# A change to a kernel

A Trainium2 kernel in Tile. Each change is traced through the code before it is run; then its result is given, and at the end why.

## The inputs

From the reference program:

~~~python
D_MODEL = 4096
BATCH = 1
SEQ = 256
DEPTH = 1
D_MIX = D_MODEL
RWKV_W = D_MIX // 2
CONV_W = D_MIX - RWKV_W
HEAD_SIZE = 64
N_HEADS = RWKV_W // HEAD_SIZE
LORA_W = 96
LORA_A = 96
CONV_K = 31
NORM_EPS = 1e-6
LN_EPS = 1e-5
GN_EPS = 1e-5 * HEAD_SIZE
SHIFT_COLS = 3 * RWKV_W + LORA_W + LORA_A
IN_COLS = SHIFT_COLS + RWKV_W + 2 * CONV_W + CONV_W
kernel_name = "hybrid_rwkv7_conformer_parallel"
_first_inputs = setup_inputs
_narrow_inputs = setup_inputs
~~~

The reference program's inputs, by name, type and shape:

~~~text
x: float32 [1, 256, 4096]
norm_pre_g: float32 [4096]
w_in: float32 [4096, 14528]
mu_shift: float32 [6336]
w0: float32 [2048]
w_lora_up: float32 [96, 2048]
a0: float32 [2048]
a_lora_up: float32 [96, 2048]
k_k: float32 [2048]
k_a: float32 [2048]
r_k: float32 [32, 64]
lnx_g: float32 [2048]
lnx_b: float32 [2048]
conv_w: float32 [31, 2048]
conv_b: float32 [2048]
cln_g: float32 [2048]
cln_b: float32 [2048]
w_pw2: float32 [2048, 2048]
b_pw2: float32 [2048]
w_out: float32 [4096, 4096]
norm_post_g: float32 [4096]
~~~

## The kernel

This version passes the check below. Parts that the changes do not touch are left out, as marked.

~~~python
from contextlib import ExitStack
import numpy as np
import concourse.bass as bass
import concourse.tile as tile
from concourse import mybir
from concourse._compat import with_exitstack
F32 = mybir.dt.float32
F32R = mybir.dt.float32r
AF = mybir.ActivationFunctionType
ALU = mybir.AluOpType
AX = mybir.AxisListType
PSUM = bass.MemoryType.PSUM
DRAM = bass.MemoryType.DRAM
P = 128
T = 256
D = 4096
W = 2048
NK = D // P
LORA = 96
CK = 31
CH = 32
NCH = T // CH
BN = 512
KC = 2
COL = dict(r=0, k=2048, v=4096, low=6144, g=6336, gv=8384, gg=10432, gc=12480)
PT = 2
RL0 = (BN + 2 * LORA) // 2
WARM = 8
SLACK = 0.0
CREDIT = 1500.0
HI_LEAD, LO_LEAD = 4, 3
APART = 4
X_EVERY = 8
MANUAL = {mybir.EngineType.PE, mybir.EngineType.DVE, mybir.EngineType.Activation}
DECAY = float(np.exp(-0.5))
PV = {}
_o = 0
for _n, _w in (("mu", 48), ("w0", 16), ("a0", 16), ("k_k", 16), ("k_a", 16),
               ("r_k", 16), ("lnx_g", 16), ("lnx_b", 16), ("conv_b", 16), ("cln_g", 16),
               ("cln_b", 16), ("conv_w", 16 * CK)):
    PV[_n] = (_o, _o + _w)
    _o += _w
PV_N = _o
CS = {}
_o = 0
for _n, _w in (("ident", 128), ("mask", 128), ("mean", 128), ("rst", NCH * (CH + 1)),
               ("bones", 128), ("eye", 16 * CH)):
    CS[_n] = (_o, _o + _w)
    _o += _w
CS_N = _o
def constants():
    c = np.zeros((P, CS_N), np.float32)
    p = np.arange(P)
    a, b = CS["ident"]
    c[:, a:b] = np.eye(P)
    a, b = CS["mask"]
    s = (p % CH)[:, None]
    j = np.arange(CH)[None, :]
    c[:, a:b] = np.concatenate([j >= s, j > s, j > s, j >= s], axis=1)
    a, b = CS["bones"]
    c[:, a:b] = (p[:, None] // 64) == (p[None, :] // 64)
    a, b = CS["mean"]
    c[:, a:b] = 1.0 / W
    a, b = CS["rst"]
    c[:, a:b] = (np.arange(NCH * (CH + 1)) % (CH + 1) != 0)[None, :]
    a, b = CS["eye"]
    l = np.arange(16)[None, :, None] % 8
    k = np.arange(CH)[None, None, :]
    c[:, a:b] = (k == 4 * l + (p // 32)[:, None, None]).reshape(P, 16 * CH)
    return c
class Meter:
    def __init__(self, eng, cost):
        self.eng = eng
        self.cost = cost
        self.ns = 0.0
    def __getattr__(self, name):
        f = getattr(self.eng, name)
        def g(*args, **kw):
            self.ns += self.cost(name, args, kw)
            return f(*args, **kw)
        return g
def _free(ap):
    n = 1
    for d in ap.shape[1:]:
        n *= d
    return n
def dve_cost(name, args, kw):
    n = _free(kw["in_"] if "in_" in kw else (kw["out"] if "out" in kw else args[0]))
    if name == "reciprocal":
        return 6.3 * n + 70
    if name in ("memset", "tensor_copy"):
        return 0.53 * n + 70
    if name == "scalar_tensor_tensor":
        return 1.04 * n + 130
    return 1.04 * n + 70
_table = [None]
def act_cost(name, args, kw):
    t = kw["func"]
    ns = 0.0
    if t not in (AF.Copy, AF.Identity, AF.Square) and t != _table[0]:
        _table[0] = t
        ns = 1290.0
    ap = sum(not isinstance(kw.get(k, 1.0), float) for k in ("scale", "bias"))
    return 0.84 * _free(kw["out"]) + 90 + 93 * ap + ns
def pe_cost(name, args, kw):
    n = _free(args[0])
    if name == "transpose":
        return 55.0
    if args[1].dtype == F32R:
        return 0.417 * n + 3.0
    return max(1.69 * n, 80.0) if args[1].shape[0] == P else 45.0
class Side:
    def __init__(self, meters, turn):
        self.turn = turn
        self.lanes = {}
        self.meters = meters
        self.base = [-1e9] * len(meters)
    def add(self, lane, gen):
        self.lanes.setdefault(lane, []).append(gen)
    def one(self, lane):
        q = self.lanes.get(lane)
        while q:
            r = next(q[0], "end")
            if r == "end":
                q.pop(0)
                continue
            return r
        return "wait"
    def step(self):
        self.turn()
        pe = self.meters[-1].ns
        for i, m in enumerate(self.meters[:-1]):
            self.base[i] = max(self.base[i], pe - m.ns - CREDIT)
        room = lambda: all(m.ns + b < pe + SLACK for m, b in zip(self.meters[:-1], self.base))
        lanes = sorted(self.lanes)
        while lanes and room():
            lanes = [l for l in lanes if room() and self.one(l) == 0]
    def drain(self, cond):
        while cond():
            self.turn()
            if all([self.one(l) == "wait" for l in sorted(self.lanes)]):
                assert not cond()
    def busy(self):
        return any(self.lanes.values())
@with_exitstack
def hybrid(ctx: ExitStack, tc, a, out):
# ... lines 147 to 149 left out
    vec = Meter(nc.vector, dve_cost)
    pe = Meter(nc.tensor, pe_cost)
    one = ctx.enter_context(tc.tile_pool(name="one", bufs=1))
    wp = ctx.enter_context(tc.tile_pool(name="wp", bufs=3))
    xp = ctx.enter_context(tc.tile_pool(name="xp", bufs=1))
    cvp = ctx.enter_context(tc.tile_pool(name="cvp", bufs=1))
    ptp = ctx.enter_context(tc.tile_pool(name="ptp", bufs=2))
    dr = ctx.enter_context(tc.tile_pool(name="dr", bufs=1, space=DRAM))
    ps_acc = ctx.enter_context(tc.tile_pool(name="ps_acc", bufs=4, space=PSUM))
    ps_tp = ctx.enter_context(tc.tile_pool(name="ps_tp", bufs=2, space=PSUM))
    ps_ch = ctx.enter_context(tc.tile_pool(name="ps_ch", bufs=1, space=PSUM))
    c_dr = dr.tile([4, P, 2, 512], F32, name="c_dr")
    y_dr = dr.tile([8, P, 512], F32, name="y_dr")
    sgc_dr = dr.tile([4, P, 1024], F32, name="sgc_dr")
    rec_dr = dr.tile([2, NCH, P, 4, 4, P], F32, name="rec_dr")
    bv_dr = dr.tile([8, P, 512], F32, name="bv_dr")
    n_dr = dr.tile([8, 4, 8, CH, CH], F32, name="n_dr")
    x_dr = dr.tile([8, 4, 8, CH, CH], F32, name="x_dr")
    cst = one.tile([P, CS["bones"][0]], F32, name="cst")
    pv = one.tile([P, PV_N], F32, name="pv")
    mlow = one.tile([LORA, 2], F32, name="mlow")
    def cs(n):
        return cst[:, CS[n][0]:CS[n][1]]
    def par(n, i):
        return pv[:, PV[n][0] + i:PV[n][0] + i + 1]
    omu = one.tile([P, 48], F32, name="omu")
    oka = one.tile([P, 16], F32, name="oka")
    omlow = one.tile([LORA, 2], F32, name="omlow")
    eps = one.tile([P, 3], F32, name="eps")
    rstd = one.tile([P, 2], F32, name="rstd")
    ss2 = one.tile([P, 2, D // BN], F32, name="ss2")
    lowh = one.tile([LORA, 2, T], F32R, name="lowh")
    lowl = one.tile([LORA, 2, T], F32R, name="lowl")
    bones = one.tile([P, P], F32R, name="bones")
    csum = one.tile([P, T], F32, name="csum")
    ident = cs("ident")
    def load_params():
        nc.sync.dma_start(out=cst, in_=a["cst"][:, 0:CS["bones"][0]])
        rw["bones"] = rw["pool"].tile([P, P], F32, name="c_sq", bufs=1)
        nc.sync.dma_start(out=rw["bones"], in_=a["cst"][:, CS["bones"][0]:CS["bones"][1]])
        nc.sync.dma_start(out=pv, in_=a["pv"])
        nc.sync.dma_start(out=mlow, in_=a["mlow"])
    def derive_params():
        hi_of(bones, rw["bones"])
        mu0, mu1 = PV["mu"]
        vec.tensor_scalar(out=omu, in0=pv[:, mu0:mu1], scalar1=-1.0, scalar2=1.0, op0=ALU.mult, op1=ALU.add)
        k0, k1 = PV["k_a"]
        vec.tensor_scalar(out=oka, in0=pv[:, k0:k1], scalar1=-1.0, scalar2=1.0, op0=ALU.mult, op1=ALU.add)
        vec.tensor_scalar(out=omlow, in0=mlow, scalar1=-1.0, scalar2=1.0, op0=ALU.mult, op1=ALU.add)
    def turn():
        tpn[0] -= tpf[0]
        tpf[0] = 0
    side = Side((vec, sca, pe), turn)
    st = {}
    rw = {}
# ... lines 205 to 207 left out
    def tp_get(shape):
        tpn[0] += 1
        return ps_tp.tile(shape, F32, name="tp")
    def tp_put():
        tpf[0] += 1
    ptn = [0]
    def pt_get(shape):
        ptn[0] += 1
        return ptp.tile(shape, F32, name="pt")
    def pt_put():
        ptn[0] -= 1
    def pt_wait():
        while ptn[0] >= PT:
            yield "wait"
    def tp_wait():
        while tpn[0] >= 2:
            yield "wait"
    def hi_of(hi, src):
        act(out=hi, in_=src, func=AF.Copy)
    def lo_of(lo, src, hi):
        vec.tensor_tensor(out=lo, in0=src, in1=hi.bitcast(F32), op=ALU.subtract)
    xT_v = a["xT"].rearrange("(kt p) t -> p kt t", p=P)
    xk_v = a["x"].rearrange("(tt p) d -> p tt d", p=P)
    XTAG = ["c_ar", "c_q", "c_bkt", "c_uv"]
    def x_load(i):
        if i < 4:
            st["xc"] = rw["pool"].tile([P, 4, T + 1], F32, name=XTAG[i], bufs=1)
        elif i % 2 == 0:
            st["xc"] = rw["pool"].tile([P, 8, T + 1], F32, name="c_st", bufs=2)
# ... lines 237 to 248 left out
    def x_hi(kt):
        act(out=st["lh"][:, kt, :], in_=st["xr", kt // 4][:, kt % 4, 0:T], func=AF.Identity, scale=st["xr", kt // 4][:, kt % 4, T:T + 1])
    def x_lo(kt):
        vec.scalar_tensor_tensor(out=st["ll"][:, kt, :], in0=st["xr", kt // 4][:, kt % 4, 0:T], scalar=st["xr", kt // 4][:, kt % 4, T:T + 1],
                                 in1=st["lh"][:, kt, :].bitcast(F32), op0=ALU.mult, op1=ALU.subtract)
    def x_rows(i):
        t = rw["pool"].tile([P, D // 4], F32, name=("c_y", "t_bk")[i % 2], bufs=1)
        nc.sync.dma_start(out=t, in_=xk_v[:, i // 4, (i % 4) * (D // 4):(i % 4 + 1) * (D // 4)])
        st["xs", i] = t
    def x_sq(i):
        t = st["xs", i]
        act(out=t, in_=t, func=AF.Square, accum_out=ss2[:, i // 4, i % 4:i % 4 + 1])
    def job_rstd():
        s1 = one.tile([P, 2], F32, name="s1")
        vec.tensor_reduce(out=s1, in_=ss2[:, :, 0:4], axis=AX.X, op=ALU.add)
        yield
        act(out=s1, in_=s1, func=AF.Sqrt, scale=1.0 / D, bias=eps[:, 0:1])
        yield
        vec.reciprocal(out=rstd, in_=s1)
        st["rstd"] = True
        yield
    def job_low(pl):
        lowT = rw["pool"].tile([LORA, 2, T], F32, name="t_0", bufs=1)
# ... lines 272 to 291 left out
        yield
        rw["low"] = True
    MUO = dict(r=0, k=16, v=32)
    def transposes(tp, src, half):
        for q in range(2):
            for tt in range(2):
                c0 = (half * 2 + q) * P
                pe.transpose(tp[:, q, tt * P:(tt + 1) * P], src[:, tt, c0:c0 + P], ident)
    def job_shift(kind, g, pt):
        rp = rw["pool"]
        for half in range(2):
            u = 2 * g + half
            while u >= 2 and not rw.get(("prepd", u - 2)):
                yield "wait"
            dst = rp.tile([P, 2 * T], F32, name="s_" + kind, bufs=2)
# ... lines 307 to 312 left out
            for q in range(2):
                act(out=dv[:, q, :], in_=tp[:, q, :], func=AF.Identity, scale=omu[:, m + q:m + q + 1])
            yield
            for q in range(2):
                vec.scalar_tensor_tensor(out=dv[:, q, 1:], in0=tp[:, q, 0:T - 1], scalar=par("mu", m + q),
                                         in1=dv[:, q, 1:], op0=ALU.mult, op1=ALU.add)
            tp_put()
# ... lines 320 to 323 left out
    HS = [slice(0, 64), slice(64, 128)]
    BS = [slice(0, 32), slice(64, 96)]
    KS = [slice(32, 64), slice(96, 128)]
    VR = (BS, KS)
    UR = (KS, BS)
    DIAG = ((0, 0), (1, 1), (1, 0), (0, 1))
    C1 = CH + 1
    def e2(x):
        return x.rearrange("p (g e) t -> p g e t", e=2)
    def c3(x):
        return x[:, 0:512].rearrange("p (c t) -> p c t", t=CH)
    def hold(t):
        vec.memset(t, 0.0)
    def crossed(out, in_):
        nc.gpsimd.dma_start(out=out[HS[0]], in_=in_[HS[0]])
        for q in range(2):
            nc.gpsimd.dma_start(out=out[HS[1], q * T:(q + 1) * T], in_=in_[HS[1], (1 - q) * T:(2 - q) * T])
    def head_sums(src, tag):
        rp = rw["pool"]
        hi = rp.tile([P, 512], F32R, name="t_1", bufs=1)
        hi_of(hi, src)
        yield
        lo = rp.tile([P, 512], F32R, name=tag, bufs=1)
# ... lines 347 to 350 left out
        sums = tp_get([P, 512])
        pe.matmul(sums, bones, hi, start=True, stop=False)
        pe.matmul(sums, bones, lo, start=False, stop=True)
        yield
        return sums
    def job_prep(u):
        rp = rw["pool"]
        lw = rp.tile([LORA, 2, T], F32, name="t_bk", bufs=1)
# ... lines 359 to 364 left out
        lwh = rp.tile([LORA, 2, T], F32R, name="t_0", bufs=1)
        lwl = rp.tile([LORA, 2, T], F32R, name="t_1", bufs=1)
# ... lines 367 to 370 left out
        sw = rp.tile([P, 16, C1], F32, name="t_sw", bufs=1)
        vec.memset(sw[:, :, 0:1], 0.0)
        av = rp.tile([P, 512], F32, name="t_a", bufs=1)
        for i in range(2):
            yield from tp_wait()
            z = tp_get([P, 2, T])
            for q in range(2):
                qc = slice(q * P, (q + 1) * P)
                pe.matmul(z[:, q, :], lwh[:, i, qc], lowh[:, i, :], start=True, stop=False)
                pe.matmul(z[:, q, :], lwh[:, i, qc], lowl[:, i, :], start=False, stop=False)
# ... lines 381 to 390 left out
        pi_ = rp.tile([P, 16, C1], F32, name="t_pi", bufs=1)
        for q in range(2):
            vec.tensor_tensor_scan(out=pi_[:, q * 8:(q + 1) * 8, :].rearrange("p c t -> p (c t)"),
                                   data0=cs("rst"),
                                   data1=sw[:, q * 8:(q + 1) * 8, :].rearrange("p c t -> p (c t)"),
                                   initial=0.0, op0=ALU.mult, op1=ALU.add)
            yield 0
        while not all((k, u) in rw for k in "krv"):
            yield "wait"
        ks, rs, vs = (rw[(k, u)] for k in "krv")
        ksv = ks.rearrange("p (q t) -> p q t", q=2)
        rsv = rs.rearrange("p (q t) -> p q t", q=2)
        t0 = rp.tile([P, 512], F32, name="t_0", bufs=1)
        t0v = t0.rearrange("p (q t) -> p q t", q=2)
        for q in range(2):
            act(out=t0v[:, q, :], in_=ksv[:, q, :], func=AF.Square, scale=par("k_k", u * 2 + q))
        yield
        pt_ = rp.tile([P, 16, C1], F32, name="t_sw", bufs=1)
        act(out=pt_, in_=pi_, func=AF.Exp, scale=-DECAY)
        yield
        act(out=pi_, in_=pi_, func=AF.Exp, scale=DECAY)
        sp = yield from head_sums(t0, "t_bk")
        t1 = rp.tile([P, 512], F32, name="t_1", bufs=1)
        act(out=t1, in_=sp, func=AF.Sqrt)
        tp_put()
        yield
        vec.tensor_scalar(out=t1, in0=t1, scalar1=1e-12, scalar2=None, op0=ALU.max)
        for q in range(4):
            vec.reciprocal(out=t1[:, q * P:(q + 1) * P], in_=t1[:, q * P:(q + 1) * P])
            yield 0
        kkn = rp.tile([P, 512], F32, name="t_0", bufs=1)
        for q in range(2):
            vec.scalar_tensor_tensor(out=kkn[:, q * T:(q + 1) * T], in0=ksv[:, q, :], scalar=par("k_k", u * 2 + q),
                                     in1=t1[:, q * T:(q + 1) * T], op0=ALU.mult, op1=ALU.mult)
            yield 0
        qd, un = u // 4, u % 4
        if un == 0:
            rw["quad", qd] = dict(pc=rp.tile([P, 4, 16], F32, name="c_pc", bufs=2))
        pc = rw["quad", qd]["pc"][:, un]
        ar = rp.tile([P, 16, 64], F32, name="c_ar", bufs=1)
        qs = rp.tile([P, 2, NCH, 64], F32, name="c_q", bufs=1)
        bkt = rp.tile([P, NCH, 2, 64], F32, name="c_bkt", bufs=1)
        uv = rp.tile([P, NCH, 2, 64], F32, name="c_uv", bufs=1)
        bk = rp.tile([P, NCH, 2, 64], F32, name="t_bk", bufs=1)
        ar4 = ar.rearrange("p (g e) (x t) -> p g (e x) t", e=2, x=2)
        bk8 = bk.rearrange("p (g e) q (x t) -> p g (e q x) t", e=2, x=2)
        vec.tensor_tensor(out=ar4[:, :, 1:3], in0=e2(c3(kkn)), in1=e2(pt_[:, :, 0:CH]), op=ALU.mult)
        yield 0
        kh = rp.tile([P, 512], F32, name="t_1", bufs=1)
        for q in range(2):
            act(out=kh[:, q * T:(q + 1) * T], in_=av[:, q * T:(q + 1) * T], func=AF.Identity,
                scale=par("k_a", u * 2 + q), bias=oka[:, u * 2 + q:u * 2 + q + 1])
        vec.tensor_tensor(out=ar4[:, :, 0::3], in0=e2(c3(rs)), in1=e2(pt_[:, :, 1:C1]), op=ALU.mult)
        yield 0
        for q in range(2):
            nc.gpsimd.dma_start(out=rec_dr[qd, :, :, un, 0, q * 64:q * 64 + 64].rearrange("c p x -> p c x"), in_=ar[:, q * 8:q * 8 + 8, :])
        vec.tensor_tensor(out=kkn, in0=kkn, in1=av, op=ALU.mult)
        yield 0
        for q in range(2):
            qc = slice(q * 8, q * 8 + 8)
            vec.tensor_tensor(out=bk8[:, :, 2 * q + 1:2 * q + 5:3], in0=e2(c3(kkn)[:, qc]), in1=e2(pi_[:, qc, 1:C1]), op=ALU.mult)
        yield
        vec.tensor_tensor(out=kh, in0=kh, in1=ks, op=ALU.mult)
        yield 0
        for q in range(2):
            qc = slice(q * 8, q * 8 + 8)
            vec.tensor_tensor(out=bk8[:, :, 2 * q:2 * q + 6:5], in0=e2(c3(kh)[:, qc]), in1=e2(pi_[:, qc, 1:C1]), op=ALU.mult)
        yield 0
        vec.tensor_copy(out=pc, in_=pt_[:, :, CH])
        yield
        bq = rp.tile([P, 512], F32, name="t_0", bufs=1)
        while tpn[0] > 0:
            yield "wait"
        qp = [tp_get([P, NCH, 64]) for _ in range(2)]
        for c in range(NCH):
            for q, h in DIAG:
                pe.matmul(qp[h][HS[q], c, :], bk[HS[h], c, q, :], ar[HS[h], q * 8 + c, :], start=True, stop=True)
        for q in range(2):
            vec.scalar_tensor_tensor(out=bq[:, q * T:(q + 1) * T], in0=rsv[:, q, :], scalar=par("r_k", u * 2 + q),
                                     in1=kh[:, q * T:(q + 1) * T], op0=ALU.mult, op1=ALU.mult)
        yield
        for h in range(2):
            vec.tensor_tensor(out=e2(qs[:, h]), in0=e2(qp[h]),
                              in1=cs("mask").rearrange("p (e j) -> p e j", e=2).unsqueeze(1).broadcast_to([P, 4, 2, 64]), op=ALU.mult)
            tp_put()
            yield 0
        for y in range(4):
            x = y % 2
            nc.gpsimd.dma_start(out=n_dr[u, y].rearrange("(h g) k j -> k h g j", h=2),
                                in_=qs[y * CH:(y + 1) * CH, :, 1 - x::2, x * CH:(x + 1) * CH])
        rw[("n", u)] = True
        for h in range(2):
            nc.gpsimd.dma_start(out=rec_dr[qd, :, :, un, 1, h * 64:h * 64 + 64].rearrange("c p x -> p c x"), in_=qs[:, h])
        bp = yield from head_sums(bq, "t_sw")
        bv = rp.tile([P, 512], F32, name="c_bv", bufs=1)
        vec.tensor_tensor(out=bv, in0=bp, in1=vs[:, 0:512], op=ALU.mult)
        crossed(bv_dr[u], bv)
        tp_put()
        yield
        for b in range(2):
            yield from tp_wait()
            t = tp_get([P, 4, P])
            for i in range(4):
                pe.transpose(t[:, i, :], bk[:, 4 * b + i].rearrange("p q x -> p (q x)"), ident)
            yield
            act(out=bkt[:, 4 * b:4 * b + 4], in_=t.rearrange("p c (h x) -> p c h x", h=2), func=AF.Copy)
            tp_put()
        for q in range(2):
            act(out=bk[:, 0:4, q, :].rearrange("p g (e t) -> p g e t", e=2), in_=e2(c3(vs)[:, q * 8:q * 8 + 8]), func=AF.Copy)
        yield
        yield from tp_wait()
        t = tp_get([P, 4, P])
        for i in range(4):
            pe.transpose(t[:, i, :], bk[:, i].rearrange("p q x -> p (q x)"), ident)
        yield
        for e in range(2):
            act(out=uv[:, e::2], in_=t.rearrange("p c (h x) -> p c h x", h=2), func=AF.Copy)
        tp_put()
        for i, t in ((2, bkt), (3, uv)):
            nc.gpsimd.dma_start(out=rec_dr[qd, :, :, un, i].rearrange("c p x -> p c x"), in_=t.rearrange("p c h x -> p c (h x)"))
        rw[("prepd", u)] = True
        yield
    def job_inv(pr):
        rp = rw["pool"]
        while ("n", 2 * pr + 1) not in rw or (pr > 1 and not rw.get(("done", pr // 2 - 1))):
            yield "wait"
        xi = rp.tile([P, 2, 8, CH], F32, name="t_x", bufs=1)
# ... lines 518 to 521 left out
        nt = rp.tile([P, 2, CH, CH], F32, name="c_y", bufs=1)
# ... lines 523 to 529 left out
        for k in range(CH - 1):
            l, m = k // 4 + 1, CH - 1 - k
            tm = rp.tile([P, 2, 8, CH], F32, name="c_sq", bufs=1)
            vec.tensor_tensor(out=tm[:, :, 0:l, 0:m], in0=xi[:, :, 0:l, k:k + 1].broadcast_to([P, 2, l, m]),
                              in1=nt[:, :, k:k + 1, k + 1:].broadcast_to([P, 2, l, m]), op=ALU.mult)
            yield 0
            vec.tensor_tensor(out=xi[:, :, 0:l, k + 1:], in0=xi[:, :, 0:l, k + 1:], in1=tm[:, :, 0:l, 0:m], op=ALU.subtract)
# ... lines 537 to 543 left out
        if pr % 2 == 0:
            quad["x"] = rp.tile([P, 4, 8, CH], F32, name="c_x", bufs=1)
        xt = quad["x"][:, pr % 2 * 2:pr % 2 * 2 + 2]
        for y in range(4):
            for un in range(2):
                for h in range(2):
                    nc.gpsimd.dma_start(out=xt[y * CH:(y + 1) * CH, un, h * 4:h * 4 + 4],
                                        in_=x_dr[2 * pr + un, y ^ (2 * h), h * 4:h * 4 + 4].rearrange("g i j -> i g j"))
        for _ in range(15):
# ... lines 553 to 555 left out
    def job_chain(qd):
# ... lines 557 to 559 left out
        d = rw.pop(("quad", qd))
        pc, xt = d["pc"], d["xt"]
        ys = rp.tile([P, 4, 4, 2, 64], F32, name="c_y", bufs=1)
        S = pz = ry = None
        RX, RD = slice(0, 64), slice(64, 128)
        UN = range(4)
        recs = {}
        def fetch(c, half):
            if c < NCH:
                if half == 0:
                    recs[c] = rp.tile([P, 4, 4, 2, 64], F32, name="c_st", bufs=2)
                un = slice(2 * half, 2 * half + 2)
                hold(recs[c][:, 2 * half, 0, 0, 0:1])
                nc.gpsimd.dma_start(out=recs[c][:, un].rearrange("p n i h x -> p (n i h x)"), in_=rec_dr[qd, c, :, un].rearrange("p n i x -> p (n i x)"))
        def swap(x):
            return x.rearrange("p b n x -> p n b x")
        def outputs(c):
            for rows in (slice(0, P),) if c % 2 == 0 else KS:
                vec.tensor_tensor(out=ys[rows, c // 2], in0=swap(pz[rows, :, :, RX]), in1=ry[rows], op=ALU.add)
        for _ in range(8):
            yield
        for half in range(2):
            fetch(0, half)
            yield
            yield
        for _ in range(5):
            yield
        for c in range(NCH):
            vr, ur = VR[c % 2], UR[c % 2]
            ar, qs, bkt, uv = (recs[c][:, :, i] for i in range(4))
            if c > 0:
                outputs(c - 1)
                Sn = rp.tile([P, 4, 2, 64], F32, name="c_s", bufs=2)
                dec = pc[:, :, c - 1::8].unsqueeze(3).broadcast_to([P, 4, 2, 64])
                if S is None:
                    vec.tensor_tensor(out=Sn, in0=swap(pz[:, :, :, RD]), in1=dec, op=ALU.mult)
                else:
                    vec.tensor_tensor(out=Sn, in0=swap(pz[:, :, :, RD]), in1=S, op=ALU.add)
                    vec.tensor_tensor(out=Sn, in0=Sn, in1=dec, op=ALU.mult)
                S = Sn
                yield
                fetch(c + 1, 0)
                yield
                fetch(c + 1, 1)
            else:
                fetch(1, 0)
            pz = ps_ch.tile([P, 2, 4, P], F32, name="pz")
            for n in UN:
                for q, h in DIAG:
                    pe.matmul(pz[HS[q ^ h], h, n, RX], qs[vr[q], n, h, :], uv[vr[q], n, h, :], start=n == 0, stop=S is None and n == 3)
            for n in UN if S is not None else ():
                for q, h in DIAG:
                    pe.matmul(pz[HS[q ^ h], h, n, RX], ar[HS[h], n, q, :], S[HS[h], n, q, :], start=False, stop=n == 3)
            if c == 0:
                fetch(1, 1)
            yield
            ry = rp.tile([P, 4, 2, 64], F32, name="t_x", bufs=1)
            act(out=ry, in_=swap(pz[:, :, :, RX]), func=AF.Copy)
            yield
            for n in UN:
                for q, h in DIAG:
                    pe.matmul(pz[ur[q], h, n, RX], xt[ur[q ^ h], n, h * 4 + c // 2, :], ry[ur[q ^ h], n, h, :], start=True, stop=True)
            yield
            act(out=uv[ur[0]], in_=swap(pz[ur[0], :, :, RX]), func=AF.Copy, scale=-1.0)
            vec.tensor_scalar(out=uv[ur[1]], in0=swap(pz[ur[1], :, :, RX]), scalar1=-1.0, scalar2=None, op0=ALU.mult)
            yield
            for n in UN if c < NCH - 1 else ():
                for q, h in DIAG:
                    pe.matmul(pz[HS[h], q, n, RD], bkt[HS[q], n, h, :], uv[HS[q], n, h, :], start=True, stop=True)
            for n in UN:
                for q, h in DIAG:
                    ro, k0 = (KS, CH) if c % 2 else (HS, 0)
                    pe.matmul(pz[ro[q ^ h], h, n, RX], qs[ur[q], n, h, k0:], uv[ur[q], n, h, :], start=True, stop=True)
            yield
        outputs(NCH - 1)
        bvs = rp.tile([P, 4, 512], F32, name="c_st", bufs=2)
        for n in UN:
            nc.gpsimd.dma_start(out=bvs[:, n], in_=bv_dr[4 * qd + n])
        yield 0
        mv = rp.tile([P, 2, 32], F32, name="c_mv", bufs=1)
        mn, vr = mv[:, 0], mv[:, 1]
        y3 = ys.rearrange("p c n h x -> p (c n h) x")
        for b in range(4):
            sl = slice(b * 8, b * 8 + 8)
            vec.tensor_reduce(out=mn[:, sl], in_=y3[:, sl, :], axis=AX.X, op=ALU.add)
            yield 0
        vec.tensor_scalar(out=mn, in0=mn, scalar1=1.0 / 64, scalar2=None, op0=ALU.mult)
        for b in range(4):
            sl = slice(b * 8, b * 8 + 8)
            yb = y3[:, sl, :]
            vec.tensor_tensor(out=yb, in0=yb, in1=mn[:, sl].unsqueeze(2).broadcast_to([P, 8, 64]), op=ALU.subtract)
            yield
            yield
            sq = rp.tile([P, 8, 64], F32, name="c_sq", bufs=1)
            act(out=sq, in_=yb, func=AF.Square)
            yield
            vec.tensor_reduce(out=vr[:, sl], in_=sq, axis=AX.X, op=ALU.add)
            yield 0
        yield
        act(out=vr, in_=vr, func=AF.Sqrt, scale=1.0 / 64, bias=eps[:, 2:3])
        yield
        yield
        vec.reciprocal(out=vr, in_=vr)
        for b in range(4):
            sl = slice(b * 8, b * 8 + 8)
            yb = y3[:, sl, :]
            vec.tensor_tensor(out=yb, in0=yb, in1=vr[:, sl].unsqueeze(2).broadcast_to([P, 8, 64]), op=ALU.mult)
            yield 0
        yield
        for n in UN:
            u = 4 * qd + n
            yo = bvs[:, n].rearrange("p (c t) -> p c t", t=CH)
            yield from tp_wait()
            t = tp_get([P, 4, P])
            for i in range(4):
                pe.transpose(t[:, i, :], ys[:, i, n].rearrange("p h x -> p (h x)"), ident)
            yield
            for q in range(2):
                sl = slice(q * 8, q * 8 + 8)
                vec.scalar_tensor_tensor(out=yo[:, sl, :].rearrange("p (g e) t -> p g (e t)", e=2), in0=t[:, :, q * 64:q * 64 + 64],
                                         scalar=par("lnx_g", u * 2 + q), in1=yo[:, sl, :].rearrange("p (g e) t -> p g (e t)", e=2),
                                         op0=ALU.mult, op1=ALU.add)
            tp_put()
            crossed(y_dr[u], bvs[:, n])
        rw[("done", qd)] = True
        yield
    def job_conv(j, u):
        for half in range(2):
# ... lines 688 to 694 left out
            for q in range(2):
                up = cvp.tile([P, CK - 1 + T], F32, name="up", bufs=3)
                vec.memset(up[:, 0:CK - 1], 0.0)
                act(out=up[:, CK - 1:], in_=tp[:, q, :], func=AF.Copy)
                ups.append(up)
            tp_put()
            yield
            c0 = j * 4 + half * 2
            c = cvp.tile([P, 2, T], F32, name="cw", bufs=2)
            for q in range(2):
                ct = c0 + q
                vec.tensor_scalar(out=c[:, q, :], in0=ups[q][:, 0:T], scalar1=par("conv_w", ct * CK), scalar2=par("conv_b", ct),
                                  op0=ALU.mult, op1=ALU.add)
            yield 0
            for k in range(1, CK):
                for q in range(2):
                    ct = c0 + q
                    vec.scalar_tensor_tensor(out=c[:, q, :], in0=ups[q][:, k:k + T], scalar=par("conv_w", ct * CK + k),
                                             in1=c[:, q, :], op0=ALU.mult, op1=ALU.add)
                    yield 0
            if c0 == 0:
                vec.tensor_tensor(out=csum, in0=c[:, 0, :], in1=c[:, 1, :], op=ALU.add)
            else:
                for q in range(2):
                    vec.tensor_tensor(out=csum, in0=csum, in1=c[:, q, :], op=ALU.add)
            nc.gpsimd.dma_start(out=c_dr[j, :, half], in_=c.rearrange("p q t -> p (q t)"))
    def job_ln():
        yield from open_conv()
        cp = cv["pool"]
        c = cp.tile([P, 16, T], F32, name="c_c")
# ... lines 725 to 738 left out
        s4 = cp.tile([P, 4, T], F32, name="ln_t", bufs=2)
        act(out=s4, in_=c[:, 0:4, :], func=AF.Square)
        for b in range(1, 4):
            sq = cp.tile([P, 4, T], F32, name="ln_q", bufs=1)
# ... lines 743 to 747 left out
        vec.tensor_tensor(out=s4[:, 0:2, :], in0=s4[:, 0:2, :], in1=s4[:, 2:4, :], op=ALU.add)
        vec.tensor_tensor(out=csum, in0=s4[:, 0, :], in1=s4[:, 1, :], op=ALU.add)
# ... lines 750 to 755 left out
        r = cp.tile([P, T], F32, name="ln_r", bufs=1)
# ... lines 757 to 763 left out
        chl = cp.tile([P, 2, 16, T], F32R, name="chl", bufs=1)
# ... lines 765 to 780 left out
    def job_gate(j, sg):
        yield from open_conv()
        cp = cv["pool"]
        if j == 0:
            cv["m"] = cp.tile([P, 16, T], F32, name="c_m")
# ... lines 786 to 789 left out
        yl = cp.tile([P, 2, 2, T], F32, name="ln_q", bufs=1)
# ... lines 791 to 807 left out
    def job_mixr():
        st["mh"] = xp.tile([P, NK, T], F32R, name="lh")
        st["ml"] = xp.tile([P, NK, T], F32R, name="ll")
        for b in range(8):
            sl = slice(2 * b, 2 * b + 2)
            hi_of(st["mh"][:, sl, :], cv["m"][:, sl, :])
            yield
            lo_of(st["ml"][:, sl, :], cv["m"][:, sl, :], st["mh"][:, sl, :])
            cv["mix"].update((2 * b, 2 * b + 1))
            yield
# ... lines 818 to 847 left out
    def ev_r0(acc):
        yield from pt_wait()
        st["r0"] = pt_get([P, 2, BN])
        for tt in range(2):
            act(out=st["r0"][:, tt, 0:RL0], in_=acc[tt], func=AF.Copy, scale=rstd[:, tt:tt + 1])
            yield
    def ev_low(acc):
        yield from pt_wait()
        pl = pt_get([P, 2, 2 * LORA])
        for tt in range(2):
            act(out=st["r0"][:, tt, RL0:BN], in_=acc[tt][:, 0:BN - RL0], func=AF.Copy, scale=rstd[:, tt:tt + 1])
            act(out=pl[:, tt, :], in_=acc[tt][:, BN - RL0:RL0], func=AF.Copy, scale=rstd[:, tt:tt + 1])
            yield
        side.add("1", job_shift("r", 0, st["r0"]))
        side.add("1", job_low(pl))
    def ev_gc(j):
        def f(acc):
            yield from pt_wait()
            sg = pt_get([P, 2, BN])
            for tt in range(2):
                act(out=sg[:, tt, :], in_=acc[tt], func=AF.Silu, scale=rstd[:, tt:tt + 1])
                yield
            nc.gpsimd.dma_start(out=sgc_dr[j], in_=sg.rearrange("p a b -> p (a b)"))
            pt_put()
        return f
    def open_conv():
        while not rw.get(("done", 1)):
            yield "wait"
        if "pool" not in cv:
            for _ in range(5):
                yield
        if "pool" not in cv:
            rw["ctx"].close()
            cv["pool"] = ctx.enter_context(tc.tile_pool(name="cp", bufs=1))
    def ev_gg(j):
        def f(acc):
            yield from pt_wait()
            sg = pt_get([P, 2, BN])
            for tt in range(2):
                act(out=sg[:, tt, :], in_=acc[tt], func=AF.Sigmoid, scale=rstd[:, tt:tt + 1])
                yield
            cv["sg"] = sg
        return f
    def ev_gv(j):
        def f(acc):
            sg = cv["sg"]
            for tt in range(2):
                vec.scalar_tensor_tensor(out=sg[:, tt, :], in0=acc[tt], scalar=rstd[:, tt:tt + 1], in1=sg[:, tt, :],
                                         op0=ALU.mult, op1=ALU.mult)
                yield
            side.add("5", job_conv(j, sg))
            if j == 3:
                side.add("5", job_ln())
        return f
    def ev_g(j):
        def f(acc):
            yield from pt_wait()
            sg = pt_get([P, 2, BN])
            for tt in range(2):
                act(out=sg[:, tt, :], in_=acc[tt], func=AF.Silu, scale=rstd[:, tt:tt + 1])
                yield
            side.add("2", job_gate(j, sg))
            if j == 3:
                side.add("2", job_mixr())
        return f
    def pre_pw(j):
        cp = cv["pool"]
        sg = cp.tile([P, 2, BN], F32, name="ln_t", bufs=2)
        nc.gpsimd.dma_start(out=sg.rearrange("p a b -> p (a b)"), in_=sgc_dr[j])
        bb = cp.tile([P, BN], F32, name="bb", bufs=2)
        nc.gpsimd.dma_start(out=bb, in_=a["b_pw2"][0:1, j * BN:(j + 1) * BN].broadcast_to([P, BN]))
        cv["pw", j] = (sg, bb)
    def ev_pw(j):
        def f(acc):
            sg, bb = cv["pw", j]
            yield from pt_wait()
            yc = pt_get([P, 2, BN])
            for tt in range(2):
                vec.tensor_tensor(out=yc[:, tt, :], in0=acc[tt], in1=bb, op=ALU.add)
                vec.tensor_tensor(out=yc[:, tt, :], in0=yc[:, tt, :], in1=sg[:, tt, :], op=ALU.mult)
                yield
            side.add("2", job_mixc(j, yc))
        return f
    NB = D // BN
    def pre_out(j):
        cp = cv["pool"]
        gb = cp.tile([P, BN], F32, name="bb", bufs=2)
        nc.gpsimd.dma_start(out=gb, in_=a["norm_post_g"][0:1, j * BN:(j + 1) * BN].broadcast_to([P, BN]))
        cv["go", j] = gb
    def out_tile(j, acc, tt, mid=None):
        gb = cv["go", j]
        junk = tp_get([P, BN])
        act(out=junk, in_=acc[tt], func=AF.Square, accum_out=ss2[:, tt, j:j + 1])
        tp_put()
        if mid:
            mid()
        vec.tensor_tensor(out=cv["o"][:, tt, j * BN:(j + 1) * BN], in0=acc[tt], in1=gb, op=ALU.mult)
    def ev_out(j):
        def f(acc):
            if j == 0:
                cv["o"] = cv["pool"].tile([P, 2, D], F32, name="chl", bufs=1)
            if j == NB - 2:
                cv["xr"] = []
                for q in range(2):
                    t = cv["pool"].tile([P, D], F32, name="c_c" if q else "c_m")
# ... lines 953 to 961 left out
    def finish(tt, acc):
        s2 = one.tile([P, 1], F32, name="s2")
        r2 = one.tile([P, 1], F32, name="r2")
        def root():
            vec.tensor_reduce(out=s2, in_=ss2[:, tt], axis=AX.X, op=ALU.add)
            act(out=s2, in_=s2, func=AF.Sqrt, scale=1.0 / D, bias=eps[:, 0:1])
        out_tile(NB - 1, acc, tt, root)
        vec.reciprocal(out=r2, in_=s2)
# ... lines 970 to 976 left out
    blocks = []
    def add(w, cols, nk, lhs, ev, pre=None):
        blocks.append(dict(w=w, cols=cols, n=sum(n for _, n in cols), nk=nk, lhs=lhs, ev=ev, pre=pre))
    X = lambda: (st["lh"], st["ll"])
    CHL = lambda: (st["ch"][:, 0], st["ch"][:, 1])
    MX = lambda: (st["mh"], st["ml"])
# ... lines 983 to 1004 left out
    for bi, k0 in head + [(bi, k0) for bi, b in enumerate(blocks[2:], 2) for k0 in range(0, b["nk"], KC)]:
# ... lines 1006 to 1008 left out
    st["lh"] = xp.tile([P, NK, T], F32R, name="lh")
    st["ll"] = xp.tile([P, NK, T], F32R, name="ll")
    st["warm"] = one.tile([P, 1], F32, name="warm")
    rw["ctx"] = ExitStack()
    rw["pool"] = rw["ctx"].enter_context(tc.tile_pool(name="rp", bufs=1))
    raws, his, los = {}, {}, {}
    def load(i, kk=None):
        if i >= len(chunks):
            return
        bi, k0 = chunks[i]
        b = blocks[bi]
        t = raws[i] if kk else wp.tile([P, KC, b["n"]], F32, name="wr", bufs=4)
        src = b["w"].rearrange("(kt p) c -> p kt c", p=P)[:, k0:k0 + KC]
        if kk is not None:
            nc.sync.dma_start(out=t[:, kk, :], in_=src[:, kk, b["cols"][0][0]:sum(b["cols"][0])])
        else:
            o = 0
            for c, n in b["cols"]:
# ... lines 1027 to 1029 left out
    def w_hi(s):
# ... lines 1031 to 1035 left out
        if bi == len(blocks) - 1 and k in KEEP:
            pool, tag, n = KEEP[k]
            t = (cv["pool"] if pool else ptp).tile([P, 2, BN], F32R, name=tag, bufs=n)
            his[s], los[s] = t[:, 0], t[:, 1]
        else:
            his[s] = wp.tile([P, blocks[bi]["n"]], F32R, name="wh", bufs=5)
        hi_of(his[s], raws[i][:, kk, :])
    def w_lo(s):
        if s >= len(slots):
            return
        bi, k, i, kk = slots[s]
        if bi == 0:
            x_lo(k)
        if s not in los:
            los[s] = wp.tile([P, blocks[bi]["n"]], F32R, name="wl", bufs=5)
        lo_of(los[s], raws[i][:, kk, :], his[s])
    def mm(acc, tt, b, k, hi, lo, start, stop):
        lh, ll = b["lhs"]()
        ts = slice(tt * P, (tt + 1) * P)
        pe.matmul(acc[tt], lh[:, k, ts], hi, start=start, stop=False)
        pe.matmul(acc[tt], lh[:, k, ts], lo, start=False, stop=False)
        pe.matmul(acc[tt], ll[:, k, ts], hi, start=False, stop=stop)
    HOLD = 22
    KEEP = {22: (1, "ln_t", 2), 23: (1, "ln_t", 2), 24: (1, "ln_q", 1), 25: (0, "pt", 2), 26: (0, "pt", 2)}
    held = []
    HL, LL, RL = HI_LEAD, LO_LEAD, 5
    with tc.manual_schedule(engines=MANUAL):
        x_load(0)
        warm = ptp.tile([P, 512], mybir.dt.bfloat16, name="pt")
        vec.memset(warm, 0.0)
        vec.memset(eps[:, 0:1], 1e-6)
        vec.memset(eps[:, 1:2], 1e-5)
        vec.memset(eps[:, 2:3], 64e-5)
        act(out=st["warm"], in_=warm[:, 0:1], func=AF.Sqrt)
        junk = ps_tp.tile([P, 512], F32, name="tp")
        for i in range(WARM):
            nc.tensor.matmul(junk, warm[:, 0:P], warm, start=True, stop=True)
        load(2)
        load(3)
        x_load(1)
        load(4)
        for s in range(HL):
            w_hi(s)
            if s >= HL - LL:
                w_lo(s - (HL - LL))
        acc = None
        evict = None
        for s, (bi, k, i, kk) in enumerate(slots):
            b = blocks[bi]
            st["slot"] = s
            if kk == 0 and i + RL < len(chunks):
                if s % X_EVERY == 0 and s // X_EVERY + 2 < 8:
                    x_load(s // X_EVERY + 2)
                load(i + RL)
            if s % 6 == 0 and 1 <= s // 6 <= 8:
                x_rows(s // 6 - 1)
            if s % 6 == 5 and 2 <= s // 6 <= 9:
                x_sq(s // 6 - 2)
            if s == 20:
# ... lines 1095 to 1097 left out
            if k == 0:
                if b["pre"]:
                    b["pre"]()
                b["acc"] = [ps_acc.tile([P, b["n"]], F32, name="acc") for _ in range(2)]
            acc = b["acc"]
            if b["lhs"] is CHL:
                side.drain(lambda: cv.get("chk", 0) <= k)
            if b["lhs"] is MX:
                side.drain(lambda: k not in cv["mix"])
            last = bi == len(blocks) - 1
            for tt in range(2):
                if last and tt == 1 and k >= HOLD:
                    held.append((k, his[s], los[s]))
                else:
                    mm(acc, tt, b, k, his[s], los[s], k == 0, k == b["nk"] - 1)
            del his[s], los[s]
            if bi == 0 and k == NK - 1:
                side.add("0", job_rstd())
            if bi == 2:
# ... lines 1117 to 1136 left out
def kernel(**inputs):
# ... lines 1138 to 1142 left out
    for n, v in arrays.items():
        aps[n] = nc.dram_tensor("in_" + n, v.shape, mybir.dt.from_np(v.dtype), kind="ExternalInput").ap()
    out = nc.dram_tensor("out_0", (T, D), F32, kind="ExternalOutput").ap()
# ... lines 1146 to 1151 left out
    def cols(v):
        return v.reshape(-1, P).T
# ... lines 1154 to 1166 left out
~~~

## The check

Each version is built for the chip and then run in the instruction-level simulator with its race detector on. The run must end, and the outputs must be finite and agree with the reference within bounds. A version can fail by a data race, a semaphore race, a deadlock, NaN or inf, wrong values, a read of memory that it has not written, or a refusal by the build. The simulator fills memory that was never written with NaN and refuses most reads of bytes that still belong to an earlier tile. Tile gives a tile its slot at its first write; tiles of one tag take their slots in the order in which the code first writes them, while other ready work may be reordered; a deadlock over slots is found when the kernel is built.

## Change 1, to the kernel above

~~~diff
--- before.py
+++ after.py
@@ -56,7 +56,7 @@
     a, b = CS["mask"]
     s = (p % CH)[:, None]
     j = np.arange(CH)[None, :]
-    c[:, a:b] = np.concatenate([j >= s, j > s, j > s, j >= s], axis=1)
+    c[:, a:b] = np.concatenate([j >= s, j > s, j >= s, j > s], axis=1)
     a, b = CS["bones"]
     c[:, a:b] = (p[:, None] // 64) == (p[None, :] // 64)
     a, b = CS["mean"]
@@ -175,7 +175,7 @@
     omu = one.tile([P, 48], F32, name="omu")
     oka = one.tile([P, 16], F32, name="oka")
     omlow = one.tile([LORA, 2], F32, name="omlow")
-    eps = one.tile([P, 3], F32, name="eps")
+    eps = one.tile([P, 5], F32, name="eps")
     rstd = one.tile([P, 2], F32, name="rstd")
     ss2 = one.tile([P, 2, D // BN], F32, name="ss2")
     lowh = one.tile([LORA, 2, T], F32R, name="lowh")
@@ -327,7 +327,10 @@
     VR = (BS, KS)
     UR = (KS, BS)
     DIAG = ((0, 0), (1, 1), (1, 0), (0, 1))
+    BKX = [[slice(2 * q, 2 * q + 6, 5) for q in range(2)], [slice(2 * q + 1, 2 * q + 5, 3) for q in range(2)]]
     C1 = CH + 1
+    def side_of(u):
+        return u // 2 % 2
     def e2(x):
         return x.rearrange("p (g e) t -> p g e t", e=2)
     def c3(x):
@@ -434,13 +437,15 @@
         bk = rp.tile([P, NCH, 2, 64], F32, name="t_bk", bufs=1)
         ar4 = ar.rearrange("p (g e) (x t) -> p g (e x) t", e=2, x=2)
         bk8 = bk.rearrange("p (g e) q (x t) -> p g (e q x) t", e=2, x=2)
-        vec.tensor_tensor(out=ar4[:, :, 1:3], in0=e2(c3(kkn)), in1=e2(pt_[:, :, 0:CH]), op=ALU.mult)
+        sd = side_of(u)
+        inner, outer = slice(1, 3), slice(0, 4, 3)
+        vec.tensor_tensor(out=ar4[:, :, outer if sd else inner], in0=e2(c3(kkn)), in1=e2(pt_[:, :, 0:CH]), op=ALU.mult)
         yield 0
         kh = rp.tile([P, 512], F32, name="t_1", bufs=1)
         for q in range(2):
             act(out=kh[:, q * T:(q + 1) * T], in_=av[:, q * T:(q + 1) * T], func=AF.Identity,
                 scale=par("k_a", u * 2 + q), bias=oka[:, u * 2 + q:u * 2 + q + 1])
-        vec.tensor_tensor(out=ar4[:, :, 0::3], in0=e2(c3(rs)), in1=e2(pt_[:, :, 1:C1]), op=ALU.mult)
+        vec.tensor_tensor(out=ar4[:, :, inner if sd else outer], in0=e2(c3(rs)), in1=e2(pt_[:, :, 1:C1]), op=ALU.mult)
         yield 0
         for q in range(2):
             nc.gpsimd.dma_start(out=rec_dr[qd, :, :, un, 0, q * 64:q * 64 + 64].rearrange("c p x -> p c x"), in_=ar[:, q * 8:q * 8 + 8, :])
@@ -448,13 +453,13 @@
         yield 0
         for q in range(2):
             qc = slice(q * 8, q * 8 + 8)
-            vec.tensor_tensor(out=bk8[:, :, 2 * q + 1:2 * q + 5:3], in0=e2(c3(kkn)[:, qc]), in1=e2(pi_[:, qc, 1:C1]), op=ALU.mult)
+            vec.tensor_tensor(out=bk8[:, :, BKX[1 - sd][q]], in0=e2(c3(kkn)[:, qc]), in1=e2(pi_[:, qc, 1:C1]), op=ALU.mult)
         yield
         vec.tensor_tensor(out=kh, in0=kh, in1=ks, op=ALU.mult)
         yield 0
         for q in range(2):
             qc = slice(q * 8, q * 8 + 8)
-            vec.tensor_tensor(out=bk8[:, :, 2 * q:2 * q + 6:5], in0=e2(c3(kh)[:, qc]), in1=e2(pi_[:, qc, 1:C1]), op=ALU.mult)
+            vec.tensor_tensor(out=bk8[:, :, BKX[sd][q]], in0=e2(c3(kh)[:, qc]), in1=e2(pi_[:, qc, 1:C1]), op=ALU.mult)
         yield 0
         vec.tensor_copy(out=pc, in_=pt_[:, :, CH])
         yield
@@ -470,14 +475,15 @@
                                      in1=kh[:, q * T:(q + 1) * T], op0=ALU.mult, op1=ALU.mult)
         yield
         for h in range(2):
-            vec.tensor_tensor(out=e2(qs[:, h]), in0=e2(qp[h]),
-                              in1=cs("mask").rearrange("p (e j) -> p e j", e=2).unsqueeze(1).broadcast_to([P, 4, 2, 64]), op=ALU.mult)
+            for e in range(2):
+                vec.tensor_tensor(out=qs[:, h, e::2], in0=qp[h][:, e::2],
+                                  in1=cs("mask")[:, CH * (e ^ sd):CH * (e ^ sd) + 64].unsqueeze(1).broadcast_to([P, 4, 64]), op=ALU.mult)
             tp_put()
             yield 0
         for y in range(4):
             x = y % 2
             nc.gpsimd.dma_start(out=n_dr[u, y].rearrange("(h g) k j -> k h g j", h=2),
-                                in_=qs[y * CH:(y + 1) * CH, :, 1 - x::2, x * CH:(x + 1) * CH])
+                                in_=qs[y * CH:(y + 1) * CH, :, (1 - x) ^ sd::2, x * CH:(x + 1) * CH])
         rw[("n", u)] = True
         for h in range(2):
             nc.gpsimd.dma_start(out=rec_dr[qd, :, :, un, 1, h * 64:h * 64 + 64].rearrange("c p x -> p c x"), in_=qs[:, h])
@@ -496,7 +502,12 @@
             act(out=bkt[:, 4 * b:4 * b + 4], in_=t.rearrange("p c (h x) -> p c h x", h=2), func=AF.Copy)
             tp_put()
         for q in range(2):
-            act(out=bk[:, 0:4, q, :].rearrange("p g (e t) -> p g e t", e=2), in_=e2(c3(vs)[:, q * 8:q * 8 + 8]), func=AF.Copy)
+            vq = c3(vs)[:, q * 8:q * 8 + 8]
+            if sd == 0:
+                act(out=bk[:, 0:4, q, :].rearrange("p g (e t) -> p g e t", e=2), in_=e2(vq), func=AF.Copy)
+            else:
+                for e in range(2):
+                    act(out=bk[:, 0:4, q, CH * (1 - e):CH * (2 - e)], in_=vq[:, e::2], func=AF.Copy)
         yield
         yield from tp_wait()
         t = tp_get([P, 4, P])
@@ -504,7 +515,7 @@
             pe.transpose(t[:, i, :], bk[:, i].rearrange("p q x -> p (q x)"), ident)
         yield
         for e in range(2):
-            act(out=uv[:, e::2], in_=t.rearrange("p c (h x) -> p c h x", h=2), func=AF.Copy)
+            act(out=uv[:, e::2], in_=t.rearrange("p c (h x) -> p c h x", h=2), func=AF.Identity, scale=eps[:, 3 + (e ^ sd):4 + (e ^ sd)])
         tp_put()
         for i, t in ((2, bkt), (3, uv)):
             nc.gpsimd.dma_start(out=rec_dr[qd, :, :, un, i].rearrange("c p x -> p c x"), in_=t.rearrange("p c h x -> p c (h x)"))
@@ -563,6 +574,8 @@
         S = pz = ry = None
         RX, RD = slice(0, 64), slice(64, 128)
         UN = range(4)
+        SIDES = ((0, slice(0, 2)), (1, slice(2, 4)))
+        PAIRS = (0, 2, 1, 3)
         recs = {}
         def fetch(c, half):
             if c < NCH:
@@ -574,8 +587,12 @@
         def swap(x):
             return x.rearrange("p b n x -> p n b x")
         def outputs(c):
-            for rows in (slice(0, P),) if c % 2 == 0 else KS:
-                vec.tensor_tensor(out=ys[rows, c // 2], in0=swap(pz[rows, :, :, RX]), in1=ry[rows], op=ALU.add)
+            if c % 2 == 0:
+                vec.tensor_tensor(out=ys[:, c // 2], in0=swap(pz[:, :, :, RX]), in1=ry, op=ALU.add)
+            else:
+                for sd, nn in SIDES:
+                    for rows in VR[1 - sd]:
+                        vec.tensor_tensor(out=ys[rows, c // 2, nn], in0=swap(pz[rows, :, nn, RX]), in1=ry[rows, nn], op=ALU.add)
         for _ in range(8):
             yield
         for half in range(2):
@@ -585,7 +602,7 @@
         for _ in range(5):
             yield
         for c in range(NCH):
-            vr, ur = VR[c % 2], UR[c % 2]
+            vrs, urs = ([R[(c + n // 2) % 2] for n in UN] for R in (VR, UR))
             ar, qs, bkt, uv = (recs[c][:, :, i] for i in range(4))
             if c > 0:
                 outputs(c - 1)
@@ -606,7 +623,7 @@
             pz = ps_ch.tile([P, 2, 4, P], F32, name="pz")
             for n in UN:
                 for q, h in DIAG:
-                    pe.matmul(pz[HS[q ^ h], h, n, RX], qs[vr[q], n, h, :], uv[vr[q], n, h, :], start=n == 0, stop=S is None and n == 3)
+                    pe.matmul(pz[HS[q ^ h], h, n, RX], qs[HS[q], n, h, :], uv[HS[q], n, h, :], start=n == 0, stop=S is None and n == 3)
             for n in UN if S is not None else ():
                 for q, h in DIAG:
                     pe.matmul(pz[HS[q ^ h], h, n, RX], ar[HS[h], n, q, :], S[HS[h], n, q, :], start=False, stop=n == 3)
@@ -616,20 +633,23 @@
             ry = rp.tile([P, 4, 2, 64], F32, name="t_x", bufs=1)
             act(out=ry, in_=swap(pz[:, :, :, RX]), func=AF.Copy)
             yield
-            for n in UN:
+            for n in PAIRS:
+                ur = urs[n]
                 for q, h in DIAG:
                     pe.matmul(pz[ur[q], h, n, RX], xt[ur[q ^ h], n, h * 4 + c // 2, :], ry[ur[q ^ h], n, h, :], start=True, stop=True)
             yield
-            act(out=uv[ur[0]], in_=swap(pz[ur[0], :, :, RX]), func=AF.Copy, scale=-1.0)
-            vec.tensor_scalar(out=uv[ur[1]], in0=swap(pz[ur[1], :, :, RX]), scalar1=-1.0, scalar2=None, op0=ALU.mult)
+            for sd, nn in SIDES:
+                ur = urs[2 * sd]
+                act(out=uv[ur[0], nn], in_=swap(pz[ur[0], :, nn, RX]), func=AF.Copy, scale=-1.0)
+                vec.tensor_scalar(out=uv[ur[1], nn], in0=swap(pz[ur[1], :, nn, RX]), scalar1=-1.0, scalar2=None, op0=ALU.mult)
             yield
             for n in UN if c < NCH - 1 else ():
                 for q, h in DIAG:
                     pe.matmul(pz[HS[h], q, n, RD], bkt[HS[q], n, h, :], uv[HS[q], n, h, :], start=True, stop=True)
-            for n in UN:
+            for n in PAIRS:
+                ur, ro, k0 = urs[n], vrs[n], CH * ((c + n // 2) % 2)
                 for q, h in DIAG:
-                    ro, k0 = (KS, CH) if c % 2 else (HS, 0)
-                    pe.matmul(pz[ro[q ^ h], h, n, RX], qs[ur[q], n, h, k0:], uv[ur[q], n, h, :], start=True, stop=True)
+                    pe.matmul(pz[ro[q ^ h], h, n, RX], qs[ur[q], n, h, k0:k0 + CH], uv[ur[q], n, h, :], start=True, stop=True)
             yield
         outputs(NCH - 1)
         bvs = rp.tile([P, 4, 512], F32, name="c_st", bufs=2)
@@ -675,10 +695,13 @@
                 pe.transpose(t[:, i, :], ys[:, i, n].rearrange("p h x -> p (h x)"), ident)
             yield
             for q in range(2):
-                sl = slice(q * 8, q * 8 + 8)
-                vec.scalar_tensor_tensor(out=yo[:, sl, :].rearrange("p (g e) t -> p g (e t)", e=2), in0=t[:, :, q * 64:q * 64 + 64],
-                                         scalar=par("lnx_g", u * 2 + q), in1=yo[:, sl, :].rearrange("p (g e) t -> p g (e t)", e=2),
-                                         op0=ALU.mult, op1=ALU.add)
+                yq = yo[:, q * 8:q * 8 + 8, :]
+                if side_of(u) == 0:
+                    yq = [(yq.rearrange("p (g e) t -> p g (e t)", e=2), t[:, :, q * 64:q * 64 + 64])]
+                else:
+                    yq = [(yq[:, e::2], t[:, :, q * 64 + CH * (1 - e):q * 64 + CH * (2 - e)]) for e in range(2)]
+                for o, i in yq:
+                    vec.scalar_tensor_tensor(out=o, in0=i, scalar=par("lnx_g", u * 2 + q), in1=o, op0=ALU.mult, op1=ALU.add)
             tp_put()
             crossed(y_dr[u], bvs[:, n])
         rw[("done", qd)] = True
@@ -1066,6 +1089,10 @@
         vec.memset(eps[:, 0:1], 1e-6)
         vec.memset(eps[:, 1:2], 1e-5)
         vec.memset(eps[:, 2:3], 64e-5)
+        for x in range(2):
+            vec.memset(eps[:, 3 + x:4 + x], 0.0)
+            for q in range(2):
+                vec.memset(eps[64 * q + 32 * x:64 * q + 32 * x + 32, 3 + x:4 + x], 1.0)
         act(out=st["warm"], in_=warm[:, 0:1], func=AF.Sqrt)
         junk = ps_tp.tile([P, 512], F32, name="tp")
         for i in range(WARM):
~~~

### Trace

1. Hunks in order.
 - `constants`: the mask columns become [>=, >, >=, >], still 128 wide.
 - `eps` grows from [P,3] to [P,5].
 - `BKX` and `side_of` are new helpers.
 - `job_prep`: slot choice in `ar`, `bk`, the mask multiply, the `n_dr` source, the v staging in `bk`, and the `uv` copy with a per-partition scale.
 - `job_chain`: `SIDES`, `PAIRS`, `outputs`, `vrs`/`urs`, 64-row first matmuls, reordered X matmuls, split `uv` writes, 32-column final matmuls, and the last transposed read.
 - Startup: memsets of `eps[:, 3:5]`.
 No semaphore, pool tag or `bufs` changes.

2. Does `side_of(u)` agree with the chain's `n // 2`? u = 4·qd + n, so u//2%2 = (2·qd + n//2)%2 = n//2 for n in 0..3. Units 0,1 are side 0 and units 2,3 are side 1, in prep and in chain alike.

3. `ar` slots. `ar4` index is e·2+x. On side 0, kkn goes to `inner` = 1,2, that is (e0,x1),(e1,x0), and r to `outer` = 0,3. An even chunk is [r,a] and an odd one [a,r]. On side 1 the two swap: even [a,r], odd [r,a]. Both slices list e=0 before e=1, as `e2(c3(kkn))` does. Between them all four slots are written.

4. `bk` slots. The index is e·4+q·2+x. `BKX[0]` is 0,5 for q=0 and 2,7 for q=1; `BKX[1]` is 1,4 and 3,6. Side 0 puts k in `BKX[0]` and b in `BKX[1]`, so even is [k,b]; side 1 gives even [b,k] and odd [k,b]. The largest index, 7, lies inside 8, and every slot is covered. Thus k shares its x with r, and b with a, in every chunk: x of k is (e+sd)%2.

5. Mask. Columns are picked as `CH * (e ^ sd)` for 64. Start 0 gives [>=,>]; start 32 gives [>,>=]. Side 0 even is [r,a] with [>=,>]; side 0 odd [a,r] with [>,>=]; side 1 even [a,r] with start 32; side 1 odd [r,a] with start 0. r always meets `j >= s` and a meets `j > s`. Shapes are [P,4,64] on `qs[:, h, e::2]`, `qp[h][:, e::2]` and the broadcast. One input is PSUM, one SBUF. `tp_put()` still follows both reads.

6. `n_dr` needs b rows by a columns. For row block x the chunk parity is `(1 - x) ^ sd`. Side 0, x=0: odd, where b and a are at x=0. Side 1, x=0: even, [b,k] and [a,r]; right. Side 1, x=1: odd, [k,b] and [r,a]; right. The shape stays [32,2,4,32]. The chunk pair is still c//2, which `xt[..., h * 4 + c // 2, :]` uses. Parts of `job_inv` are left out; its printed lines work per 32×32 block and show no chunk parity.

7. Is v on the rows of k? The staging into `bk[:, 0:4, q, ...]` puts v of parity e at x=e on side 0, and at `CH*(1-e)`, x=1-e, on side 1. That is x = e^sd. After the transpose, rows q·64 + x·32 + t hold it. The copy `uv[:, e::2]` scales by `eps[:, 3 + (e ^ sd)]`. The startup loop sets column 3+x to 0 everywhere, then 1 on rows 64q+32x for 32. So V rows keep v exactly and U rows become 0. Nonzero rows start at 0, 32, 64, 96, each 32 long, legal for the Vector engine.

8. Who writes `eps` columns 3 and 4 before the read? The six memsets come with the other `eps` memsets, before any prep job; each full-column memset precedes its partial ones on one tile, and Tile orders these overlaps and the later Scalar read. Growth is 8 bytes a partition, too small to matter. `func=AF.Identity, scale=` with a [P,1] operand is a form already used for `omu`, and the Trainium skill's ScalarE page gives func(scale·in + bias) with PSUM input allowed.

9. Do the 64-row first matmuls add anything wrong? `qs[HS[q], n, h, :]` by `uv[HS[q], n, h, :]` now sums the b rows too, times the zeros of step 7. qs is finite: the exponent in a 32-step chunk is at most about 0.61·32 = 19.4. The extra terms are 0. For this c, `uv` comes from a fresh record, so U rows are not yet overwritten; the later `uv` writes follow the matmuls as tracked write-after-read.

10. `has_written` here: for n=0, DIAG covers both row halves of both banks h with `start=True`; n=1..3 find clear bits and overwrite, then the S matmuls add. The PSUM page of the Trainium skill gives exactly that clear per bank and quadrant. No half is left without its clear.

11. X solve, c=0: `urs` is KS for n=0,1 and BS for n=2,3, the a rows (x=1 and x=0). c=1 swaps them; c=7 is like c=1. `ur[q ^ h]` selects rows of `xt` and `ry` on the same side. `start=True` clears bits in quadrants of bank h, but nothing accumulates after the `ry` copy, so the order `PAIRS` cannot lose a partial sum. Do different row tiles meet in one bank and quadrant? For bank 0, quadrant 32-63 comes only from rows 32-63 and 0-31 from 0-31; bank 1 crosses halves, still one row tile per quadrant.

12. `uv` split. Side 0 at c=0: Scalar reads 32-63, Vector 96-127; side 1: Scalar 0-31, Vector 64-95. The two engines never share a quadrant of a bank, and Tile orders same-bank pairs of two engines in `pz` in any case. `uv[ur[0], nn]` is [32,2,2,64], equal to the swapped PSUM slice.

13. State update sums 64 rows of `bkt` and `uv`: k with v at x=e^sd, b with u at the other x. `bkt` comes from `bk` before v overwrites `bk`. Both sides agree.

14. Final matmul. `ro = vrs[n]`, `k0 = CH*((c + n//2)%2)`. c=0, n=0: BS, columns 0..31 (r). c=0, n=2: KS, columns 32..63 (r). c=7, n=0: KS, 32..63; n=3: BS, 0..31. Output is 32 rows at 0/64 or 32/96. For bank 0, quadrant 32-63 is written from rows 0-31 and quadrant 0-31 from rows 32-63, again one row tile per quadrant.

15. `outputs`: does an even chunk read unwritten PSUM on rows the final matmul now skips? Every RX row was written by the first group, and UR rows again by the X solve, so the values are finite. Those junk rows of `ys` are replaced by the odd chunk: side 0 rows `VR[1]` = KS, side 1 rows `VR[0]` = BS, where the odd r lies. Over c=0..7 every `ys` slot ends right.

16. Read-out. Statistics are per row over x, so row order is immaterial. Side 1 reads parity e at `q*64 + CH*(1-e)` into `yq[:, e::2]`, [P,4,32] on both sides, matching x=1-e. `yq` inside the list comprehension is still the old view when evaluated. `bvs` is in time order and is not affected.

17. Waits: no yield or `tp_get` is added or dropped; extra Vector and Scalar instructions sit between the same yields, so slot order within each job is unchanged. The left-out lines of `job_chain` stand before `d`.

18. Weighing: no step left a fault. The riskiest new access is the 64-row first matmul over U rows of `uv`; it closes by `scale=eps[:, 3 + (e ^ sd):4 + (e ^ sd)]`, whose columns are fully written at startup. The remaining risk lies in unseen inversion lines that might depend on parity. Forecast: the version should pass.

Verdict before the run: it passes the check (chance of passing: 88 in 100).

### Result

The version failed with a data race.

~~~text
PsumBankConflict: PSUM bank conflict (core 0): PE WRITE(pz_7106) and the earlier PE WRITE(pz_7106) both use PSUM bank 6, partitions 64-95, and nothing orders them: the earlier instruction is PE instruction #3291 and engine PE is only synchronized with PE instructions through #3246. PSUM collision: two Tensor Engine matmuls from different row tiles (stationary operands at SBUF partitions 64 and 0, tiling mode 64x64) write the same PSUM bank quadrant (partitions 64-127 and 64-127) without ordering. The PE array runs different row tiles of one tiling mode concurrently; on trn2 this is NRT error 1004 (PSUM_COLLISION) at 4 or more fp32 columns per matmul and silently wrong sums at 1-2 columns.
Prior Instruction I-7121 :  PE Matmult out=[dt.float32@pz_7106_set+65920:[[1024, 64], [1, 64]]] in=[dt.float32@c_st_6909_set+132992:[[2048, 64], [1, 64]], dt.float32@c_st_6909_set+132736:[[2048, 64], [1, 64]]] start_tensor_calc=False stop_tensor_calc=False tile_size=(64, 64) tile_position=(64, 64) 
Current Instruction I-7125 :  PE Matmult out=[dt.float32@pz_7106_set+65536:[[1024, 64], [1, 64]]] in=[dt.float32@c_s_7052_set+64:[[512, 64], [1, 64]], dt.float32@c_st_6909_set+64:[[2048, 64], [1, 64]]] start_tensor_calc=False stop_tensor_calc=False tile_size=(64, 64) tile_position=(0, 64) 
~~~

## Trying a fix

The message names two PE writes of pz in bank 6, partitions 64-127, both in 64x64 mode: the earlier reads stationary rows from 64, the current one from 0, and PE is synchronized only through #3246. Offset 65920 is 384 elements past 65536, so the earlier is the first group's n=3, q=1, h=0; the current is the S matmul n=0, q=1, h=0. The first group reads `HS[q]`, the S group `HS[h]`, and both write `HS[q ^ h]` of bank h, so both pairs with q != h collide. The old 32-row operands gave the first group another tiling mode; `qs[HS[q], n, h, :]` set the fault off. Returning to 32 rows would mix row tiles 0 and 32 between the sides. A repair must give each bank and half one row tile: S products with q != h go to RD of bank q, and `ry` adds them.

~~~diff
--- before.py
+++ after.py
@@ -624,8 +624,8 @@
             for n in UN:
                 for q, h in DIAG:
-                    pe.matmul(pz[HS[q ^ h], h, n, RX], qs[HS[q], n, h, :], uv[HS[q], n, h, :], start=n == 0, stop=S is None and n == 3)
+                    pe.matmul(pz[HS[q ^ h], h, n, RX], qs[HS[q], n, h, :], uv[HS[q], n, h, :], start=n == 0, stop=(S is None or q != h) and n == 3)
             for n in UN if S is not None else ():
                 for q, h in DIAG:
-                    pe.matmul(pz[HS[q ^ h], h, n, RX], ar[HS[h], n, q, :], S[HS[h], n, q, :], start=False, stop=n == 3)
+                    pe.matmul(pz[HS[q ^ h], q, n, RX if q == h else RD], ar[HS[h], n, q, :], S[HS[h], n, q, :], start=q != h and n == 0, stop=n == 3)
             if c == 0:
                 fetch(1, 1)
@@ -633,4 +633,7 @@
             ry = rp.tile([P, 4, 2, 64], F32, name="t_x", bufs=1)
             act(out=ry, in_=swap(pz[:, :, :, RX]), func=AF.Copy)
+            if S is not None:
+                for h in range(2):
+                    vec.tensor_tensor(out=ry[HS[1], :, h, :], in0=pz[HS[1], 1 - h, :, RD], in1=ry[HS[1], :, h, :], op=ALU.add)
             yield
             for n in PAIRS:
~~~

In both groups bank b, half s now takes rows of half `s ^ b`, so no quadrant meets two row tiles. RD is free until the state update, which follows the `ry` read through X and `uv`. The new starts clear only upper-half bits, where RX is complete; lower-half sums continue. No tile, slot or yield is added. The add takes one PSUM input. What remains is a second fault hidden behind the first, most likely in the parity of unseen lines. Chance of passing: 84 in 100.

The patched version passed the check.

The run confirms that the conflict is gone, that no second fault shows, and that values stay within bounds; the patched version was not run on a chip. The patch cures the fault: each bank and half keeps one row tile from the first group through the state matmuls. It keeps the 64-row matmuls. For c > 0 the X solve now also waits for two Vector additions into `ry`. One row tile for each bank and half was one way to repair it, not a necessity as written above: an ordering between the first group and the state matmuls would also meet the rule.

## Why change 1 failed

The rule that decides the case is in the message and on the PSUM page of the Trainium skill: different row tiles of one tiling mode must not write one bank and quadrant unordered. Before the change the first group took 32 rows, `vr[q]`, and so another mode than the state matmuls; by the message's wording that protected them. A chip is harmed by the fault: the page measured error 1004 from 4 fp32 columns, and these matmuls have 64.

The trace in hindsight. Step 9 examined the 64-row matmuls only for values and for the later `uv` writes, and step 10 examined the handover to the state matmuls only for `has_written`: "n=1..3 find clear bits and overwrite, then the S matmuls add". Neither asked which row tile writes each quadrant. Steps 11 and 14 did ask that for the X solve and the final matmuls, correctly. The same question, put to the first group and the state group together, finds the fault.

Step 18 named the 64-row matmul as the riskiest access but closed it with the zero scale, which concerns values and orders nothing. The claim "no step left a fault" was therefore unsupported. Its remaining worry, inversion lines that might depend on parity, was not borne out: the patched version passes with those lines as they were.

To carry over. When a change alters the row or column extent of a matmul, list tile size and stationary start partition for it and for neighbouring matmuls into the same PSUM bank and quadrant; equal tile sizes with different row starts collide unless something orders them.
